# A change to a kernel

A Trainium2 kernel in raw Bass. Each change is traced through the code before it is run; then its result is given, and at the end why.

## The inputs

From the reference program:

~~~python
D_MODEL = 1024
BATCH = 1
SEQ = 256
DEPTH = 1
MOBA_HEADS = 8
MOBA_HEAD_DIM = 64
MOBA_BLOCK = 256
MOBA_TOPK = 3
MOBA_Q_CHUNK = 32
GLA_HEADS = 4
GLA_DK = D_MODEL // 2 // GLA_HEADS
GLA_DV = D_MODEL // GLA_HEADS
GLA_GATE_RANK = 16
GLA_GATE_TAU = 16.0
GLA_CHUNK = 64
T5_BUCKETS = 32
T5_MAX_DIST = 128
D_FF = 4 * D_MODEL
EPS = 1e-6
MOBA_WIDTH = MOBA_HEADS * MOBA_HEAD_DIM
GLA_K_WIDTH = GLA_HEADS * GLA_DK
GLA_V_WIDTH = GLA_HEADS * GLA_DV
IN_SPLIT_SIZES = (MOBA_WIDTH, MOBA_WIDTH, MOBA_WIDTH,
                  GLA_K_WIDTH, GLA_K_WIDTH, GLA_V_WIDTH, GLA_GATE_RANK, GLA_V_WIDTH,
                  D_MODEL, D_MODEL)
IN_SPLIT_POINTS = tuple(sum(IN_SPLIT_SIZES[:i + 1]) for i in range(len(IN_SPLIT_SIZES) - 1))
D_IN = sum(IN_SPLIT_SIZES)
DEPTH_2 = 2
N_EVEN = (DEPTH_2 + 1) // 2
N_ODD = DEPTH_2 // 2
RMS_EPS = 1e-6
LN_EPS = 1e-5
W_A = D_MODEL
CONV_K = 31
A_GROUPS = 8
H_B = 4
DQK_B = D_MODEL // (2 * H_B)
DV_B = D_MODEL // H_B
W_B = H_B * DV_B
def setup_inputs(seed=0):
    out = dict(first_inputs(seed))
    for name, value in second_inputs(seed + 1).items():
        if name != "x":
            out[name + "_2"] = value
    return out
def setup_inputs(seed=0):
    import zlib
    import numpy as np
    out = dict(_drawn_inputs(seed))
    spreads = {}
    factors = {'moba_q_norm_g': 5.94,
     'moba_k_norm_g': 7.471,
     'even_conv_b_2': 3.439,
     'even_gn_b_2': 6.295,
     'even_hn_g_2': 2.911,
     'odd_g_q_2': 8.0,
     'odd_g_kv_2': 4.124}
    for name, (base, spread) in spreads.items():
        noise = np.random.default_rng([zlib.crc32(name.encode()), seed]).standard_normal(out[name].shape)
        drawn = base * np.exp(spread * noise) if base else spread * noise
        out[name] = jnp.asarray(drawn.astype(out[name].dtype))
    for name, factor in factors.items():
        out[name] = (out[name] * factor).astype(out[name].dtype)
    return out
~~~

## The kernel

This version passes the check below. Parts that the changes do not touch are left out, as marked.

~~~python
import math
from contextlib import ExitStack
import concourse.bass as bass
from concourse import mybir
F32 = mybir.dt.float32
F32R = mybir.dt.float32r
I32 = mybir.dt.int32
ALU = mybir.AluOpType
ACT = mybir.ActivationFunctionType
AX = mybir.AxisListType
P = 128
TOK = 256
NT = TOK // P
D = 1024
# ... lines 15 to 34 left out
def program(nc, A, out):
    ctx = ExitStack()
    with ctx:
        def sb(name, shape, dt=F32, c=ctx):
            return c.enter_context(nc.sbuf_tensor(name, shape, dt))
        sems = {}
        def sem(name):
            if name not in sems:
                sems[name] = ctx.enter_context(nc.semaphore(name))
            return sems[name]
        w_in, e_in, o_in = A["w_in"][0], A["even_w_in_2"][0], A["odd_w_in_2"][0]
# ... lines 46 to 65 left out
        for n in range(2):
            chunk(f"bm{n}", A["w_branch_moba"][0], 512 * n, 512, 4, "ym")
            chunk(f"bg{n}", A["w_branch_gla"][0], 512 * n, 512, 8, "yg")
        for part in (range(0, 4), range(4, 8)):
            for n in range(2):
                chunk(f"wo{n}", A["w_out"][0], 512 * n, 512, 8, "mix", part)
        for n in range(8):
            chunk(f"up{n}", A["w_up"][0], 512 * n, 512, 8, "n2")
        for n in range(2):
            chunk(f"dn{n}", A["w_down"][0], 512 * n, 512, 32, "u")
        if STAGES >= 2:
            for name, n0 in [("ea0", 0), ("eg", 7168), ("eb0", 1024), ("ea1", 512), ("eb1", 1536), ("eq", 3072), ("ek", 3584),
# ... lines 78 to 80 left out
            for part in (range(8, 16), range(0, 4), range(4, 8)):
                for n in range(2):
                    chunk(f"ey{n}", A["even_w_out_2"][0], 512 * n, 512, 16, "ey", part)
        if STAGES >= 3:
            ukv, uq = A["odd_w_ukv_2"][0], A["odd_w_uq_2"][0]
# ... lines 86 to 95 left out
            chunk("ofd", A["odd_w_fd_2"][0], 0, 512, 4, "fr")
            for n in range(2):
                chunk(f"oy{n}", A["odd_w_out_2"][0], 512 * n, 512, 12, "oy")
# ... lines 99 to 101 left out
        AUX = [("vec",)] + split_keys("n1", 8) + [("bias",)]
        AUX += [("qkT", w, j) for w in range(2) for j in range(2)]
        AUX += [("glT",), ("qk0", 0), ("qk0", 1)] + [("qk1", p, i) for i in range(2) for p in range(2)]
        AUX += [("gz", 0), ("gz", 1)]
        AUX += [("pt", i) for i in range(6)]
        AUX += [("gqT", 0), ("gqT", 1), ("gkT", 0), ("gkT", 1)]
        AUX += [("pv", 0), ("pv", 1), ("kdt", 0), ("kdt", 1), ("ga", 0), ("ga", 1)]
        AUX += [("kv", j, i) for j in range(3) for i in range(2)]
        AUX += [("o", t, i) for t in range(2) for i in range(2)]
        AUX += split_keys("ym", 4) + split_keys("yg", 8) + split_keys("mix", 8) + split_keys("n2", 8)
        AUX += split_keys("u", 32)
# ... lines 113 to 119 stand in the diff
            AUX += split_keys("eh", 8) + split_keys("ea", 8)
        if STAGES >= 3:
            AUX += split_keys("on", 8) + split_keys("cq", 3) + split_keys("ckv", 2) + [("krT",)]
            AUX += [("dft", g) for g in range(4)] + split_keys("fr", 4) + [("knT", j) for j in range(4)]
            AUX += [("qnT", j) for j in range(4)] + [("qrT", j) for j in range(2)]
            for h in range(8):
                AUX += [("os", h)] + [("opt", h - 1)] * (h >= 1) + [("opv", (h - 3) // 2)] * (h >= 3 and h % 2)
            AUX += [("opt", 7), ("opv", 3)] + split_keys("yd", 4) + split_keys("yc", 8)
        PLACE = {key: i for i, key in enumerate(AUX)}
        SPLITS = {key: i for i, key in enumerate(k for k in AUX if k[0] == "tr")}
        raw = [sb(f"raw{i}", [P, UNIT]) for i in range(RAW)]
# ... lines 131 to 133 left out
        XN = sb("XN", [P, NT, D])
        a_hi, a_lo = sb("a_hi", [P, 8, TOK], F32R), sb("a_lo", [P, 8, TOK], F32R)
        b_hi, b_lo = sb("b_hi", [P, 12, TOK], F32R), sb("b_lo", [P, 12, TOK], F32R)
        ident = sb("ident", [P, P])
# ... lines 138 to 167 left out
        def flat(ap):
            while len(ap.shape) > 2:
                ap = ap.rearrange("p a b -> p (a b)") if len(ap.shape) == 3 else \
                    ap.rearrange("p a b c -> p (a b c)") if len(ap.shape) == 4 else \
                    ap.rearrange("p a b c d -> p (a b c d)")
            return ap
# ... lines 174 to 177 left out
        onehot = flat(GQK[0:33, 0, 0:1])
        ST = [flat(B0[:, :, :]).rearrange("p (h v) -> p h v", h=4),
              flat(B1[:, 0:4]).rearrange("p (h v) -> p h v", h=4),
              flat(B1[:, 4:8]).rearrange("p (h v) -> p h v", h=4)]
        QD = flat(QKN[:, 0]).rearrange("p (h c) -> p h c", h=4)
        KI = flat(QKN[:, 1]).rearrange("p (h c) -> p h c", h=4)
        KD = QKT[:, 0]
        KDT = flat(QKT[:, 1]).rearrange("p (t h d) -> p t h d", t=2, h=4)
        OG = PR[:, 0:2048].rearrange("p (t n) -> p t n", t=2)
        GA = PR[:, 2048:3072].rearrange("p (t h c) -> p t h c", t=2, h=4)
        SGO = flat(PT[:, 0:16]).rearrange("p (t n) -> p t n", t=2)
        YM = GQK[:, 0]
        SG = flat(T[:, :, :, :]).rearrange("p (w t n) -> p w t n", w=2, t=2)
# ... lines 191 to 196 left out
        c3 = ExitStack()
        if STAGES >= 2:
            AV = sb("AV", [P, NT, D], c=c3)
            EQK = sb("EQK", [P, 2, NT, 512], c=c3)
            EQT = sb("EQT", [P, 2, 4, TOK], c=c3)
            EV = sb("EV", [P, NT, 4, 258], c=c3)
            ETMP = sb("ETMP", [P, NT, 512], c=c3)
            WS = sb("WS", [P, 2, D], c=c3)
            SOB = sb("SOB", [P, NT, D], c=c3)
            gng, gnb = sb("gng", [P, D], c=c3), sb("gnb", [P, D], c=c3)
            gates = sb("gates", [P, NT, 2, 2, 4], c=c3)
            gbias = sb("gbias", [P, 16], c=c3)
            rone = sb("rone", [4, 2, TOK], c=c3)
            mcol = sb("mcol", [P, 2, 2, NT, 4], c=c3)
            den = sb("den", [P, 4, 2, NT], c=c3)
# ... lines 212 to 223 stand in the diff
            YTMP = AV
            wcv_in = SOB[0:31, 0]
            FW = SOB[0:31, 1, 0:512].rearrange("p (w c) -> p w c", w=2)
            STEP, PAD = 98, 15
            F_ROWS = ((0, 0, PAD, P - PAD), (0, STEP - PAD, 0, PAD + P - STEP),
                      (1, 0, PAD + P - STEP, STEP - PAD), (1, 2 * STEP - PAD - P, 0, 2 * P - 2 * STEP + PAD))
            I_COLS = ((0, 0, STEP), (STEP, 0, P - STEP), (0, P - STEP, 2 * STEP - P), (2 * STEP - P, 0, TOK - 2 * STEP))
            FROM = (((0, 0),), ((0, 1), (1, 2)), ((1, 3),))
            INTO = (((0, 0), (1, 1)), ((1, 2), (2, 3)))
            def spectrum(b, w):
                return SOB[:, b, 512 * w:512 * w + 512] if b < 2 else junk[:, 512 * w:512 * w + 512]
            BLOCKS = ((0, 0, 0, 0, 256), (0, 1, 256, 128, 128), (1, 0, 0, 0, 128), (1, 1, 128, 0, 256))
            RF, RX = XN[0:4, 0, 0:512].rearrange("p (d t) -> p d t", d=2), XN[0:4, 0, 512:1024].rearrange("p (d t) -> p d t", d=2)
            RG, RM = XN[0:4, 1, 0:512].rearrange("p (d t) -> p d t", d=2), XN[0:4, 1, 512:1024].rearrange("p (d t) -> p d t", d=2)
        c3.close()
# ... lines 239 to 269 left out
        def bank(key):
            return aux[PLACE[key] % 4]
        def aux_wait(e, key):
            i = PLACE[key]
            e.wait_ge(sem(f"aux_ready{i % 4}"), i // 4 + 1)
        def aux_free(ins, key):
            ins.then_inc(sem(f"aux_free{PLACE[key] % 4}"), 1)
        def aux_done(e, key):
            i = PLACE[key]
            e.wait_ge(sem(f"aux_free{i % 4}"), i // 4 + 1)
# ... lines 280 to 327 left out
        def halves(key):
            return bank(key)[:, :].rearrange("p (k t) -> p k t", k=2)
        block = ctx.enter_context(nc.Block())
        @block.sync
        def _(sp):
            for n in range(2):
                cs = slice(512 * n, 512 * n + 512)
                sp.dma_start(H[:, :, cs], A["x"][0].rearrange("(t p) d -> p t d", p=P)[:, :, cs]
# ... lines 336 to 349 left out
        def _(pool):
            chain = Chain(pool, "pool_chain")
            pool.memset(vec_in[:, :], 0.0).then_inc(sem("vec_zero"), 1)
            chain(pool.memset(ident[:, :], 0.0))
            pool.affine_select(out=ident[:, :], in_=ident[:, :], compare_op=ALU.not_equal, fill=1.0, base=0,
                               pattern=[[-1, P]], channel_multiplier=1).then_inc(sem("ident"), 1)
            pool.wait_ge(sem("vec_zero"), 1)
            chain(pool.memset(t5x[:, :], NEG))
            pool.dma_start(t5x[0:32, :], A["t5_bias"]).then_inc(sem("t5_in"), 16)
            pool.dma_start(onehot, A["onehot"]).then_inc(sem("t5_in"), 16)
            pool.dma_start(gup[:, :], A["gla_gate_up"][0]).then_inc(sem("gup_in"), 16)
            for name, key in VEC_LOADS[1::2]:
                r, n = VEC_ROWS[name]
                pool.dma_start(vec_in[r:r + n, :], A[key][0].rearrange("(r c) -> r c", c=P)).then_inc(sem("vec_in_pool"), 16)
            aux_done(pool, ("bias",))
            pool.dma_start(A["skew"][:, 0], bias_rows).then_inc(sem("bias_out"), 16)
            pool.wait_ge(sem("bias_out"), 16)
            one = bass.AP(tensor=A["skew"].tensor, offset=A["skew"].offset, ap=[[512 * P, 8], [0, P - 1], [1, 384]])
            pool.dma_start(A["skew"][:, 1:P, 0:384], one).then_inc(sem("skew_out"), 16)
            pool.wait_ge(sem("skew_out"), 16)
            for a in range(2):
                src = bass.AP(tensor=A["skew"].tensor, offset=A["skew"].offset + 512 * P * a + P - 1,
                              ap=[[511, P], [1024 * P, 4], [1, TOK]])
                pool.dma_start(B1[:, 4 * a:4 * a + 4], src).then_inc(sem("bias_in"), 16)
            for t in range(NT):
                aux_done(pool, ("ga", t))
                chain(pool.affine_select(out=GA[:, t], in_=GA[:, t], compare_op=ALU.is_ge, fill=0.0, base=0,
                                         pattern=[[0, 4], [1, P]], channel_multiplier=-1))
                pool.memset(GA[0:64, t, :, 64:128], 0.0).then_inc(sem("ga_masked"), 1)
# ... lines 379 to 385 stand in the diff
                    pool.dma_start(FW[:, :, P * a:P * a + P], rows[0:31, :, 0:P]).then_inc(sem("wcv_in"), 16)
                for j, (_, p0, r0, n) in enumerate(F_ROWS):
# ... lines 388 to 401 stand in the diff
                        v = DW[:, h, d].rearrange("p (b c) -> p b c", b=3)[:, 0:3:2]
                        pool.affine_select(out=v, in_=v, compare_op=ALU.is_ge, fill=0.0, base=0,
                                           pattern=[[0, 2], [1 - 2 * d, P]], channel_multiplier=2 * d - 1
                                           ).then_inc(sem("dw_masked"), 1)
                aux_wait(pool, ("num", 3, 1, 1))
                pool.dma_start(post_g, A["even_g_post_2"][0].partition_broadcast(P)).then_inc(sem("post_in"), 16)
            if STAGES >= 3:
                pool.wait_ge(sem("h_out"), 2 * NT)
                pool.dma_start(pos_i[:, :], A["positions_2"][0].rearrange("(t p) -> p t", p=P),
                               allow_slow_non_contiguous=True).then_inc(sem("pos_in"), 16)
                pool.dma_start(invf[:, :], A["inv_freq"].partition_broadcast(P)).then_inc(sem("pos_in"), 16)
                pool.dma_start(dft_s[:, :], A["dft_s"].rearrange("(t p) n -> p t n", p=P)).then_inc(sem("dft_in"), 16)
                pool.dma_start(dft_c[:, :], A["dft_c"].rearrange("a p n -> p a n")).then_inc(sem("dft_in"), 16)
                pool.dma_start(post2[:, :], A["odd_g_post_2"][0].partition_broadcast(P)).then_inc(sem("post_in"), 16)
        @block.scalar
        def _(act):
            chain = Chain(act, "act_chain")
            at = [0]
# ... lines 420 to 424 left out
            def pump(c, ahead=SPLIT - 1):
                last = min(CH[CI[c]]["units"][-1] + ahead, len(UN) - 1)
                while at[0] <= last:
                    u = at[0]
                    act.wait_ge(sem(f"raw_in{u % RAW}"), 16 * (u // RAW + 1))
                    if u >= SPLIT:
                        act.wait_ge(sem("units_used"), u - SPLIT + 1)
                    act.activation(w_view(whi[u % SPLIT], u), w_view(raw[u % RAW], u), ACT.Copy
                                   ).then_inc(sem("hi_done"), 1)
                    at[0] += 1
            def split_hi(name, ks, g=None):
                for j in range(ks[0] // 2, (ks[-1] + 2) // 2):
                    key = ("tr", name, j)
                    aux_wait(act, key)
                    for i in range(min(2, ks[-1] + 1 - 2 * j)):
                        hi = act_tile(name, 2 * j + i)[0]
                        if g is None:
                            ins = act.activation(hi, halves(key)[:, i], ACT.Copy)
                        else:
                            ins = act.activation(hi, halves(key)[:, i], ACT.Copy, scale=g(2 * j + i))
                    ins.then_inc(sem("hi_split"), 1)
            def rstd(ap, n, eps=0):
                use("natural_log_exp_and_others")
                chain(act.activation(ap, ap, ACT.Ln, scale=1.0 / n, bias=epsc[0:ap.shape[0], eps:eps + 1]))
                return act.activation(ap, ap, ACT.Exp, scale=-0.5)
# ... lines 450 to 458 left out
            def copy_out(c, dst, t, func=ACT.Copy, scale=1.0):
# ... lines 460 to 462 left out
                acc_free(act.activation(dst, acc_of(c, t), func, scale=scale), c)
            act.wait_ge(sem("vec_zero"), 1)
            for name, key in VEC_LOADS[0::2]:
                r, n = VEC_ROWS[name]
                act.dma_start(vec_in[r:r + n, :], A[key][0].rearrange("(r c) -> r c", c=P)).then_inc(sem("vec_in"), 16)
            for name, key in (("mq", "moba_q_norm_g"), ("mk", "moba_k_norm_g")):
                r = VEC_ROWS[name][0]
                for i in range(2):
                    act.dma_start(vec_in[r:r + 1, 64 * i:64 * i + 64], A[key]).then_inc(sem("vec_in"), 16)
# ... lines 472 to 474 left out
            aux_done(act, ("vec",))
# ... lines 476 to 480 left out
            for w, c in enumerate(("mq", "mk")):
                pump(c)
                for t in range(NT):
                    acc_wait(act, c, t)
                    act.activation(QKN[:, w, t], acc_of(c, t), ACT.Square, scale=rms(0, t)).then_inc(sem("q_square"), 1)
                act.wait_ge(sem("q_sum"), 2 * w + 2)
                rstd(flat(qst[:, w]), 64).then_inc(sem("q_rstd"), 1)
# ... lines 488 to 496 left out
            aux_wait(act, ("glT",))
# ... lines 498 to 509 left out
            for j in range(2):
                aux_wait(act, ("gz", j))
# ... lines 512 to 522 left out
            act.activation(T4, T3, ACT.Exp, scale=-1.0 / 16).then_inc(sem("g_exp"), 1)
            act.wait_ge(sem("g_rest"), 1)
            act.activation(T2, T2, ACT.Exp, scale=1.0 / 16).then_inc(sem("g_exp"), 1)
# ... lines 526 to 528 left out
            for i in range(6):
                aux_wait(act, ("pt", i))
# ... lines 531 to 534 left out
            for t in range(NT):
                aux_wait(act, ("kdt", t))
                aux_free(act.activation(flat(KDT[:, t]), bank(("kdt", t))[:, :], ACT.Copy), ("kdt", t))
            for t in range(NT):
                aux_wait(act, ("ga", t))
# ... lines 540 to 544 left out
            for t in range(NT):
                for i in range(2):
                    aux_wait(act, ("o", t, i))
# ... lines 548 to 554 left out
            rstd(flat(gst[:, :]), 256).then_inc(sem("g_rstd"), 1)
# ... lines 556 to 579 left out
            for n in range(9):
                if n < 8:
                    pump(f"up{n}")
                    for t in range(NT):
                        copy_out(f"up{n}", RL[:, n % 2, t], t, ACT.Relu, rms(1, t))
# ... lines 585 to 588 left out
            if STAGES >= 2:
# ... lines 590 to 614 left out
                for t in range(NT):
                    copy_out("ea0", AV[:, t, 0:512], t, scale=rms(2, t))
                pump("eb0")
                use("natural_log_exp_and_others")
                aux_wait(act, ("gat", 1))
                chain(act.activation(flat(RX), bank(("gat", 1))[0:4, :], ACT.Abs))
                chain(act.activation(flat(RX), flat(RX), ACT.Exp, scale=-1.0))
                act.activation(flat(RX), flat(RX), ACT.Ln, bias=epsc[0:4, 2:3]).then_inc(sem("eg_ln"), 1)
                for t in range(NT):
                    copy_out("eb0", ETMP[:, t], t, ACT.Sigmoid, rms(2, t))
                for n in range(2):
                    key = ("ws", 0, n)
                    aux_wait(act, key)
                    aux_free(act.activation(WS[:, 0, 512 * n:512 * n + 512], bank(key)[:, :], ACT.Copy, scale=64.0), key)
                for n in range(2):
                    key = ("ws", 1, n)
                    aux_wait(act, key)
# ... lines 632 to 642 stand in the diff
                    copy_out("eb1", ETMP[:, t], t, ACT.Sigmoid, rms(2, t))
# ... lines 644 to 660 stand in the diff
                def turned_heads(w):
                    for j in range(2):
                        aux_wait(act, ("eqT", w, j))
                        aux_free(act.activation(EQT[:, w, 2 * j:2 * j + 2], halves(("eqT", w, j)), ACT.Copy,
                                                scale=(1.0, 128.0 ** -0.5)[w]), ("eqT", w, j))
                def group_rstd(i):
                    act.wait_ge(sem("bn_done"), i + 1)
                    rstd(bag[:, 8 * i:8 * i + 8, 1], 1, eps=1).then_inc(sem("bn_rstd"), 1)
                def conv_silu(i):
                    use("silu_and_others")
                    for t in range(NT):
# ... lines 672 to 674 left out
                def numerators(h):
                    act.wait_ge(sem("den"), h + 1)
                    for t in range(NT):
                        aux_free(act.activation(HM[:, t, 256 * h:256 * h + 256], bank(("num", h, 0, t))[:, 0:256],
                                                ACT.Copy, scale=den[:, h, 0, t:t + 1]), ("num", h, 0, t))
# ... lines 680 to 693 left out
                for t in range(NT):
                    copy_out("ev0", EV[:, t, 0:2, 0:256], t, scale=rms(2, t))
# ... lines 696 to 698 left out
                for t in range(NT):
                    copy_out("ev1", EV[:, t, 2:4, 0:256], t, scale=rms(2, t))
# ... lines 701 to 705 left out
                for t in range(NT):
                    aux_done(act, ("num", 3, 1, t))
# ... lines 708 to 712 left out
                rstd(flat(est[:, :]), 256).then_inc(sem("h_rstd"), 1)
# ... lines 714 to 726 left out
            if STAGES >= 3:
# ... lines 728 to 730 left out
                for w, (c, n) in enumerate((("oq", 384), ("okv", 256))):
                    pump(c)
                    for t in range(NT):
                        acc_wait(act, c, t)
                        act.activation(junk[:, 512 * t:512 * t + n], acc_of(c, t)[:, 0:n], ACT.Square, scale=rms(3, t),
                                       accum_out=cst[:, w, t:t + 1])
                        if w == 1:
                            act.activation(KR0[:, t], acc_of(c, t)[:, 256:320], ACT.Copy, scale=rms(3, t))
                        ins = act.activation(XN[:, t, 384 * w:384 * w + n], acc_of(c, t)[:, 0:n], ACT.Copy,
                                             scale=rms(3, t))
# ... lines 741 to 759 left out
                def keys(n):
                    pump(f"oc{n}")
                    for t in range(NT):
                        acc_wait(act, f"oc{n}", t)
                        act.activation(KN[:, t, 2 * n:2 * n + 2],
                                       acc_of(f"oc{n}", t).rearrange("p (h w d) -> p h w d", h=2, w=2)[:, :, 0],
                                       ACT.Copy, scale=cst[:, 1, t:t + 1]).then_inc(sem("kn_copied"), 1)
                gate("oz0", lambda t: SZC[:, t, 0:512])
                for g in range(4):
                    aux_wait(act, ("dft", g))
# ... lines 770 to 781 left out
                for j in range(4):
                    aux_wait(act, ("qnT", j))
                    aux_free(act.activation(QNT[:, 2 * j:2 * j + 2], halves(("qnT", j)), ACT.Copy, scale=192.0 ** -0.5),
                             ("qnT", j))
                for j in range(2):
                    aux_wait(act, ("qrT", j))
# ... lines 788 to 791 left out
                def exponentials(h):
                    aux_wait(act, ("os", h))
# ... lines 794 to 798 left out
                def turned(h):
                    aux_wait(act, ("opt", h))
# ... lines 801 to 810 left out
        def _(dve):
            chain = Chain(dve, "dve_chain")
            at = [0]
            def pump(c, ahead=SPLIT - 1, between=None):
                last = min(CH[CI[c]]["units"][-1] + ahead, len(UN) - 1)
                while at[0] <= last:
                    u = at[0]
                    at[0] += 1
                    if u not in BY_POOL:
                        lo_part(dve, u).then_inc(sem("lo_done"), 1)
                        if between:
                            between()
            def split_lo(name, ks, g=None):
                for j in range(ks[0] // 2, (ks[-1] + 2) // 2):
                    key = ("tr", name, j)
                    aux_wait(dve, key)
# ... lines 827 to 846 left out
            aux_wait(dve, ("vec",))
# ... lines 848 to 852 left out
            aux_wait(dve, ("bias",))
# ... lines 854 to 869 left out
            for w in range(2):
                for j in range(2):
                    key = ("qkT", w, j)
                    aux_wait(dve, key)
# ... lines 874 to 877 left out
            for p in range(2):
                key = ("qk0", p)
                aux_wait(dve, key)
# ... lines 881 to 885 left out
            for i in range(2):
                for p in range(2):
                    key = ("qk1", p, i)
                    hs = slice(4 * p + 2 * i, 4 * p + 2 * i + 2)
                    aux_wait(dve, key)
# ... lines 891 to 906 left out
            dve.tensor_tensor_scan(flat(T3), rmask[:, :], flat(T2), 0.0, ALU.mult, ALU.add).then_inc(sem("g_cum"), 1)
# ... lines 908 to 913 left out
            dve.reciprocal(flat(pst[:, 2]), flat(pst[:, 1])).then_inc(sem("p_recip"), 1)
            dve.wait_ge(sem("g_exp"), 1)
            chain(dve.tensor_copy(edl[:, :, :], T1.rearrange("p h (j e) -> p h j e", e=64)[:, :, :, 63]))
            for j in range(2):
                hs = slice(2 * j, 2 * j + 2)
                aux_wait(dve, ("gqT", j))
# ... lines 920 to 922 left out
            for j in range(2):
                hs = slice(2 * j, 2 * j + 2)
                aux_wait(dve, ("gkT", j))
# ... lines 926 to 931 left out
            for t in range(NT):
                aux_wait(dve, ("pv", t))
# ... lines 934 to 938 left out
            for j in range(3):
                for i in range(2):
                    key = ("kv", j, i)
                    aux_wait(dve, key)
# ... lines 943 to 967 left out
            for n in range(2):
                cs = slice(512 * n, 512 * n + 512)
                pump(f"bm{n}")
                for t in range(NT):
                    acc_done(dve, f"gm{n}", t)
                    acc_wait(dve, f"bm{n}", t)
                    acc_free(dve.tensor_tensor(MX[:, t, cs], acc_of(f"bm{n}", t), SG[:, 0, t, cs], ALU.mult), f"bm{n}")
# ... lines 975 to 977 left out
                for t in range(NT):
                    acc_done(dve, f"gg{n}", t)
                    acc_wait(dve, f"bg{n}", t)
                    acc_free(dve.tensor_tensor(MTMP, acc_of(f"bg{n}", t), SG[:, 1, t, cs], ALU.mult), f"bg{n}")
                    acc_done(dve, f"bg{n}", t)
                    acc_done(dve, f"bm{n}", t)
                    ins = dve.tensor_tensor(MX[:, t, cs], MX[:, t, cs], MTMP, ALU.add)
# ... lines 985 to 1011 left out
            if STAGES >= 2:
# ... lines 1013 to 1021 left out
                for t in range(NT):
                    acc_wait(dve, "eg", t)
                    for d in range(2):
                        ins = dve.scalar_tensor_tensor(out=gates[:, t, :, d],
# ... lines 1026 to 1028 left out
                                                       op0=ALU.mult, op1=ALU.add)
# ... lines 1030 to 1032 left out
                ins = dve.tensor_scalar(flat(RF), bank(("gat", 1))[0:4, :], 0.0, None, ALU.min)
                aux_free(ins, ("gat", 1))
                aux_done(dve, ("gat", 1))
                chain(dve.tensor_tensor(flat(RF), flat(RF), flat(RX), ALU.subtract))
                dve.tensor_tensor_scan(RX[:, 0], rone[:, 0], RF[:, 0], 0.0, ALU.mult, ALU.add)
                chain(dve.tensor_tensor_scan(RX[:, 1, ::-1], rone[:, 0], RF[:, 1, ::-1], 0.0, ALU.mult, ALU.add))
                aux_wait(dve, ("gat", 0))
                aux_free(dve.tensor_tensor(flat(RG), bank(("gat", 0))[0:4, :], flat(RX), ALU.subtract), ("gat", 0))
                aux_done(dve, ("gat", 0))
                dve.tensor_tensor_scan(RM[:, 0], RG[:, 0], rone[:, 1], 0.0, ALU.max, ALU.add)
                chain(dve.tensor_tensor_scan(RM[:, 1, ::-1], RG[:, 1, ::-1], rone[:, 1], 0.0, ALU.max, ALU.add))
                dve.tensor_tensor(flat(RF), flat(RX), flat(RM), ALU.add).then_inc(sem("m_rows"), 1)
                def gate_values(n):
                    cs = slice(512 * n, 512 * n + 512)
                    for t in range(NT):
                        acc_done(dve, f"ea{n}", t)
# ... lines 1049 to 1062 stand in the diff
                    for t in range(NT):
                        key = ("cvT", n, t)
                        aux_wait(dve, key)
                        aux_free(dve.tensor_tensor(AV[:, t, cs], bank(key)[:, :], cvb[:, cs], ALU.add), key)
                def group_stats(i):
                    for t in range(NT):
                        aux_done(dve, ("cvT", i, t))
                        for g in range(4):
                            ins = dve.bn_stats(bst[:, 8 * i + 4 * t + g], AV[:, t, P * (4 * i + g):P * (4 * i + g + 1)])
                    chain(ins)
                    for g in range(8):
                        ins = dve.bn_aggr(bag[:, 8 * i + g], bst[:, 8 * i + g])
                    ins.then_inc(sem("bn_done"), 1)
                def group_norm(i):
                    dve.wait_ge(sem("gn_in"), 32)
                    dve.wait_ge(sem("bn_rstd"), i + 1)
                    cs = slice(512 * i, 512 * i + 512)
# ... lines 1080 to 1084 left out
                    for t in range(NT):
                        ins = dve.tensor_tensor(AV[:, t, cs], AV[:, t, cs], gng[:, cs], ALU.mult)
                    chain(ins)
                    for t in range(NT):
                        dve.tensor_tensor(AV[:, t, cs], AV[:, t, cs], gnb[:, cs], ALU.add).then_inc(sem("gn_out"), 1)
                def conv_out(i):
                    cs = slice(512 * i, 512 * i + 512)
                    for t in range(NT):
                        acc_done(dve, f"ez{i}", t)
                        dve.wait_ge(sem("gn_silu"), 2 * i + t + 1)
                        dve.tensor_tensor(AV[:, t, cs], XN[:, t, cs], SZA[:, t, cs], ALU.mult
                                          ).then_inc(sem("ya_ready"), 1)
                def denominators(h):
                    banks = [(d, t) for d in range(2) for t in range(NT)]
                    for d, t in banks:
                        aux_wait(dve, ("num", h, d, t))
                        ins = dve.tensor_tensor(den[:, h, d, t:t + 1], bank(("num", h, d, t))[:, 256:257],
                                                mcol[:, 1, d, t, h:h + 1], ALU.max)
                    chain(ins)
                    for d, t in banks:
                        one = den[:, h, d, t:t + 1]
                        ins = dve.scalar_tensor_tensor(out=one, in0=bank(("num", h, d, t))[:, 256:257], scalar=-1.0,
# ... lines 1107 to 1110 left out
                    for t in range(NT):
                        dve.wait_ge(sem("den"), h + 1)
                        aux_done(dve, ("num", h, 0, t))
                        hs = HM[:, t, 256 * h:256 * h + 256]
                        aux_free(dve.scalar_tensor_tensor(out=hs, in0=bank(("num", h, 1, t))[:, 0:256],
                                                          scalar=den[:, h, 1, t:t + 1], in1=hs,
                                                          op0=ALU.mult, op1=ALU.add), ("num", h, 1, t))
                def gate_product(n):
                    cs = slice(512 * n, 512 * n + 512)
                    for t in range(NT):
                        acc_done(dve, f"eo{n}", t)
                        acc_done(dve, f"ew{n}", t)
                        ins = dve.tensor_tensor(SOB[:, t, cs], SOB[:, t, cs], ETMP[:, t], ALU.mult)
                        ins.then_inc(sem("etmp_used"), 1)
                def heads_gated(n):
                    dve.wait_ge(sem("h_rstd"), 1)
                    dve.wait_ge(sem("etmp_used"), 2 * n + 2)
                    for t in range(NT):
                        for h in (2 * n, 2 * n + 1):
                            hs = slice(256 * h, 256 * h + 256)
                            ins = dve.scalar_tensor_tensor(out=HM[:, t, hs], in0=HM[:, t, hs], scalar=est[:, t, h:h + 1],
                                                           in1=SOB[:, t, hs], op0=ALU.mult, op1=ALU.mult)
# ... lines 1133 to 1138 stand in the diff
                aux_wait(dve, ("mcol",))
                dve.tensor_scalar(flat(mcol[:, 0]), bank(("mcol",))[:, 0:16], -1.0, None, ALU.mult)
                aux_free(dve.tensor_copy(flat(mcol[:, 1]), bank(("mcol",))[:, 16:32]), ("mcol",))
# ... lines 1142 to 1150 stand in the diff
                group_norm(0)
                pump("ev0", 3)
                group_stats(1)
                pump("ev1", 2)
                for h in range(4):
                    key = ("kq", h)
                    aux_wait(dve, key)
                    dve.wait_ge(sem("dw_masked"), 2 * h + 2)
                    for d, st, o, a, n in BLOCKS:
                        ins = dve.tensor_tensor(DW[:, h, d, o:o + n], DW[:, h, d, o:o + n],
                                                halves(key)[:, st, a:a + n], ALU.mult)
                    aux_free(ins, key)
# ... lines 1163 to 1184 left out
                def times_gain(c, n, i, g, tmp):
                    if n == 0:
                        dve.wait_ge(sem("post_in"), 16 * (i + 1))
                    for t in range(NT):
                        dve.wait_ge(sem("y_squared"), 4 * i + 2 * n + t + 1)
                        cs = slice(512 * n, 512 * n + 512)
                        acc_free(dve.tensor_tensor(tmp[:, t, cs], acc_of(f"{c}{n}", t), g[:, cs], ALU.mult), f"{c}{n}")
                def add_normed(c, i, tmp):
                    dve.wait_ge(sem("y_rstd"), i + 1)
                    for n in range(2):
                        cs = slice(512 * n, 512 * n + 512)
                        for t in range(NT):
                            acc_done(dve, f"{c}{n}", t)
                            dve.scalar_tensor_tensor(out=H[:, t, cs], in0=tmp[:, t, cs], scalar=yrms[:, i, t:t + 1],
                                                     in1=H[:, t, cs], op0=ALU.mult, op1=ALU.add
# ... lines 1200 to 1204 left out
            if STAGES >= 3:
# ... lines 1206 to 1215 left out
                for w in range(2):
                    k, a = flat(turns[:, w]), flat(ang[:, :])
                    chain(dve.tensor_scalar(k, a, 1.0 / (2 * math.pi), 0.25 * w, ALU.mult, ALU.add))
                    chain(dve.tensor_scalar(k, k, magic, magic, ALU.add, ALU.subtract))
                    u = flat(trig[:, w])
                    chain(dve.scalar_tensor_tensor(out=u, in0=k, scalar=-C1, in1=a, op0=ALU.mult, op1=ALU.add))
                    chain(dve.scalar_tensor_tensor(out=u, in0=k, scalar=-C2, in1=u, op0=ALU.mult, op1=ALU.add))
                    chain(dve.scalar_tensor_tensor(out=u, in0=k, scalar=-C3, in1=u, op0=ALU.mult, op1=ALU.add))
                    chain(dve.tensor_scalar(k, u, 0.5 * math.pi * w, 3.1415925, ALU.add, ALU.min))
# ... lines 1225 to 1256 left out
                def key_tiles(j):
                    aux_wait(dve, ("knT", j))
                    aux_free(dve.tensor_copy(KNT[:, 2 * j:2 * j + 2], halves(("knT", j))), ("knT", j))
                pump("oz0")
                aux_wait(dve, ("krT",))
# ... lines 1262 to 1289 left out
                def heads_out(p):
                    key = ("opv", p)
                    aux_wait(dve, key)
# ... lines 1293 to 1299 left out
                for h in range(8):
                    aux_wait(dve, ("os", h))
                    dve.tensor_reduce(omx[:, h], halves(("os", h)), AX.X, ALU.max, negate=True).then_inc(sem("o_max"), 1)
# ... lines 1303 to 1317 left out
        def _(pe):
# ... lines 1319 to 1348 left out
            def take(key):
                assert AUX[order[0]] == key, (AUX[order[0]], key)
                i = order[0]
                order[0] += 1
                if i >= 4:
                    pe.wait_ge(sem(f"aux_free{i % 4}"), i // 4)
                return aux[i % 4]
            def give(ins, key):
                ins.then_inc(sem(f"aux_ready{PLACE[key] % 4}"), 1)
# ... lines 1358 to 1367 left out
            pe.wait_ge(sem("ident"), 1)
# ... lines 1369 to 1405 left out
            def logits(out_ap, p, hp, t, ns):
                rows = slice(64 * p, 64 * p + 64)
# ... lines 1408 to 1480 left out
            for j in range(3):
                rows = slice(64 * (j % 2), 64 * (j % 2) + 64)
# ... lines 1483 to 1492 left out
            for t in range(NT):
                pe.wait_ge(sem("ga_masked"), t + 1)
                for i in range(2):
                    b = take(("o", t, i))
                    for h in (2 * i, 2 * i + 1):
                        cs = slice(TOK * (h % 2), TOK * (h % 2) + TOK)
                        ins = pe.matmul(b[:, cs], GA[:, t, h], GV[:, t, 256 * h:256 * h + 256], start=True, stop=False,
                                        skip_group_check=True)
                        for j in (2 * t, 2 * t + 1):
# ... lines 1502 to 1504 left out
                            ins = pe.matmul(b[r0:r0 + 64, cs], QD[:, h, 64 * j:64 * j + 64], ST[j - 1][:, h],
                                            start=False, stop=True, skip_group_check=True)
                    give(ins, ("o", t, i))
            product("gm0")
            for t in range(NT):
                aux_done(pe, ("pv", t))
# ... lines 1511 to 1551 left out
            if STAGES >= 2:
# ... lines 1553 to 1560 left out
                for k in range(2):
                    b = take(("gat", k))
                    for d in range(2):
                        for t in range(NT):
                            ins = pe.transpose(b[0:4, TOK * d + P * t:TOK * d + P * t + P], gates[:, t, k, d], ident[:, :])
                    give(ins, ("gat", k))
                pe.wait_ge(sem("wcv_in"), 48)
                for w in range(2):
                    for n in range(2):
                        b = take(("ws", w, n))
                        give(pe.matmul(b[:, :], FW[:, w, 1::2],
                                       wcv_in[:, 512 * n:512 * n + 512], start=True, stop=True), ("ws", w, n))
                product("ea1")
                def transformed(n):
                    pe.wait_ge(sem("u_gated"), 2 * n + 2)
                    for i in range(3):
                        b = take(("fx", n, i))
                        for t, j in FROM[i]:
                            ins = pe.matmul(b[:, :], FT[:, j, 1::2], AV[:, t, 512 * n:512 * n + 512],
# ... lines 1580 to 1598 stand in the diff
                for g, R in enumerate((RG, RF)):
                    for d in range(2):
                        for t in range(NT):
# ... lines 1602 to 1611 stand in the diff
                def turn_heads(w, c):
                    for t in range(NT):
                        acc_done(pe, c, t)
                    for j in range(2):
                        b = take(("eqT", w, j))
                        for i in range(2):
                            for t in range(NT):
                                k = 2 * j + i
                                ins = pe.transpose(b[:, TOK * i + P * t:TOK * i + P * t + P],
                                                   EQK[:, w, t, P * k:P * k + P], ident[:, :])
                        give(ins, ("eqT", w, j))
                turn_heads(0, "eq")
# ... lines 1624 to 1627 left out
                for w in range(2):
                    for j in range(2):
                        aux_done(pe, ("eqT", w, j))
                for h in range(4):
                    b = take(("kq", h))
                    for st in range(NT):
                        ins = pe.matmul(b[:, TOK * st:TOK * st + TOK], EQT[:, 1, h, P * st:P * st + P], EQT[:, 0, h],
                                        start=True, stop=True)
                    give(ins, ("kq", h))
                product("ev1", 2, 4)
                pe.wait_ge(sem("even_consts"), 1)
                def numerators(h):
                    for t in range(NT):
                        acc_done(pe, f"ev{h // 2}", t)
                    aux_done(pe, ("kq", h))
                    for d in range(2):
                        for t in range(NT):
                            b = take(("num", h, d, t))
                            src = {(0, 0): [(0, 0)], (0, 1): [(1, 0), (2, 1)], (1, 0): [(0, 0), (1, 1)],
                                   (1, 1): [(2, 1)]}[d, t]
                            for i, (blk, st) in enumerate(src):
                                ins = pe.matmul(b[:, 0:257], DW[:, h, d, P * blk:P * blk + P], EV[:, st, h, 0:257],
                                                start=i == 0, stop=i == len(src) - 1)
                            give(ins, ("num", h, d, t))
# ... lines 1652 to 1671 left out
            if STAGES >= 3:
                def turn_pairs(key, src):
                    b = take(key)
                    for i in range(2):
                        for t in range(NT):
                            ins = pe.transpose(b[:, TOK * i + P * t:TOK * i + P * t + P], src(i, t), ident[:, :])
                    give(ins, key)
# ... lines 1679 to 1759 left out
                for h in range(8):
                    b = take(("os", h))
                    rows = slice(64 * (h % 2), 64 * (h % 2) + 64)
# ... lines 1763 to 1803 left out
def kernel(**inputs):
# ... lines 1805 to 1810 left out
    A = {name: nc.dram_tensor("in_" + name, a.shape, mybir.dt.from_np(a.dtype), kind="ExternalInput").ap()
         for name, a in arrays.items()}
    A["skew"] = nc.dram_tensor("skew", (8, P, 512), F32, kind="Internal").ap()
# ... lines 1814 to 1817 left out
~~~

## The check

Each version is built for the chip and then run in the instruction-level simulator with its race detector on. The run must end, and the outputs must be finite and agree with the reference within bounds. A version can fail by a data race, a semaphore race, a deadlock, NaN or inf, wrong values, a read of memory that it has not written, or a refusal by the build. The simulator fills memory that was never written with NaN and refuses most reads of bytes that still belong to an earlier tile. The race detector takes semaphore waits and drains, with what follows from them, as order. Queue order serves between TensorE's matmuls and transposes, except in the row-tile case below; on another engine it does not order a compute instruction's write after an earlier compute instruction's read, whatever the distance. It also counts as data races, when nothing orders them, two engines on one PSUM bank and 32-partition quadrant, reads included; two matmuls from different row tiles of one tiling mode into one bank and quadrant; and two Pool instructions in which different Q7 cores both read or both write the same 16 partitions, the cores being counted from each operand's start partition. A wait on an engine's compute instruction covers its earlier compute instructions. Most reads of SBUF or PSUM bytes last written under another tensor's name are refused, padding included.

## Change 1, to the kernel above

~~~diff
--- before.py
+++ after.py
@@ -113,7 +113,7 @@
         if STAGES >= 2:
             AUX += split_keys("en", 8) + [("gat", 0), ("gat", 1)] + [("ws", w, n) for w in range(2) for n in range(2)]
             AUX += [("fx", 0, b) for b in range(3)] + [("cvT", 0, t) for t in range(NT)] + [("mcol",)]
-            AUX += [("mb", h) for h in range(4)] + [("fx", 1, b) for b in range(3)]
+            AUX += [("fx", 1, b) for b in range(3)]
             AUX += [("eqT", 0, j) for j in range(2)] + [("cvT", 1, t) for t in range(NT)] + [("eqT", 1, j) for j in range(2)]
             AUX += [("kq", h) for h in range(4)]
             AUX += [("num", h, d, t) for h in range(4) for d in range(2) for t in range(2)]
@@ -212,12 +212,13 @@
             est = sb("est", [P, NT, 4], c=c3)
             bst, bag = sb("bst", [P, 16, 6], c=c3), sb("bag", [P, 16, 2], c=c3)
             FT = sb("FT", [P, 4, 2 * P], c=c3)
-            FI = sb("FI", [P, 2, 4, P], c=c3)
+            FI = sb("FI", [P, 4, P], c=c3)
             cvb = sb("cvb", [P, D], c=c3)
             c3w = ExitStack()
             DW = sb("DW", [P, 4, 2, 384], c=c3w)
             c3w.close()
             e_hi, e_lo = sb("e_hi", [P, 4, TOK], F32R, c=c3), sb("e_lo", [P, 4, TOK], F32R, c=c3)
+            MB = flat(EQT[:, :, :, :]).rearrange("p (h d t) -> p h d t", h=4, d=2)
             HM = flat(EQK[:, :, :, :]).rearrange("p (t n) -> p t n", t=NT)
             SZA = flat(EQT[:, :, :, :]).rearrange("p (t n) -> p t n", t=NT)
             post_g = flat(EV[:, 0])[:, 0:D]
@@ -379,7 +380,7 @@
             if STAGES >= 2:
                 pool.wait_ge(sem("units_used"), CH[CI["dn0"]]["units"][0] + 1)
                 chain(pool.memset(FT[:, :, :], 0.0))
-                chain(pool.memset(FI[:, :, :, :], 0.0))
+                chain(pool.memset(FI[:, :, :], 0.0))
                 pool.dma_start(wcv_in, A["even_conv_w_2"][0]).then_inc(sem("wcv_in"), 16)
                 rows = A["dft_s"].rearrange("n (a c) -> n a c", a=2)
                 for a in range(2):
@@ -388,14 +389,26 @@
                     pool.dma_start(FT[p0:p0 + n, j].rearrange("p (a c) -> p a c", a=2), rows[r0:r0 + n, :, 0:P]).then_inc(sem("ft_in"), 16)
                 odd = A["dft_s"].rearrange("(f two) (a c) -> f two a c", two=2, a=2)
                 for j, (p0, m0, n) in enumerate(I_COLS):
-                    for w in range(2):
-                        for a in range(2):
-                            pool.dma_start(FI[64 * a:64 * a + 64, w, j, p0:p0 + n], odd[0:64, 1, (a + w) % 2, m0:m0 + n]
-                                           ).then_inc(sem("fi_in"), 16)
+                    for a in range(2):
+                        pool.dma_start(FI[64 * a:64 * a + 64, j, p0:p0 + n], odd[0:64, 1, a, m0:m0 + n]
+                                       ).then_inc(sem("fi_in"), 16)
                 pool.dma_start(gbias[:, :], A["even_b_gate_2"][0].partition_broadcast(P)).then_inc(sem("gbias_in"), 16)
                 pool.dma_start(cvb[:, :], A["even_conv_b_2"][0].partition_broadcast(P)).then_inc(sem("cvb_in"), 16)
                 pool.dma_start(gng[:, :], A["even_gn_g_2"][0].partition_broadcast(P)).then_inc(sem("gn_in"), 16)
                 pool.dma_start(gnb[:, :], A["even_gn_b_2"][0].partition_broadcast(P)).then_inc(sem("gn_in"), 16)
+                def swap_halves(n):
+                    for b in range(3):
+                        aux_done(pool, ("fx", n, b))
+                        for a in range(2):
+                            own, other = slice(64 * a, 64 * a + 64), slice(64 - 64 * a, 128 - 64 * a)
+                            pool.dma_start(spectrum(b, 1)[other], spectrum(b, 0)[own]).then_inc(sem(f"swapped{b}"), 16)
+                swap_halves(0)
+                swap_halves(1)
+                pool.wait_ge(sem("m_rows"), 1)
+                pool.dma_start(A["skew"][0, 0:4], flat(RM)).then_inc(sem("rm_out"), 16)
+                pool.wait_ge(sem("rm_out"), 16)
+                rows = bass.AP(tensor=A["skew"].tensor, offset=A["skew"].offset, ap=[[0, P], [512, 4], [1, 512]])
+                pool.dma_start(MB.rearrange("p h d t -> p h (d t)"), rows).then_inc(sem("mb_in"), 16)
                 for h in range(4):
                     pool.wait_ge(sem("dw_exp"), h + 1)
                     for d in range(2):
@@ -632,11 +645,20 @@
                     for a in range(2):
                         rows = slice(64 * a, 64 * a + 64)
                         ins = act.activation(WS[rows, 1, 512 * n:512 * n + 512], bank(key)[rows, :], ACT.Copy,
-                                             scale=(-64.0, 64.0)[a])
+                                             scale=(64.0, -64.0)[a])
                     aux_free(ins, key)
                 pump("ea1")
                 for t in range(NT):
                     copy_out("ea1", AV[:, t, 512:1024], t, scale=rms(2, t))
+                def spectra_out(n):
+                    if n == 1:
+                        aux_done(act, ("cvT", 0, 0))
+                        aux_done(act, ("cvT", 0, 1))
+                    for b in range(3):
+                        key = ("fx", n, b)
+                        aux_wait(act, key)
+                        aux_free(act.activation(spectrum(b, 0), bank(key)[:, :], ACT.Copy), key)
+                spectra_out(0)
                 pump("eb1")
                 for t in range(NT):
                     act.wait_ge(sem("u_gated"), t + 1)
@@ -644,17 +666,17 @@
                 aux_done(act, ("mcol",))
                 use("natural_log_exp_and_others")
                 act.activation(flat(mcol[:, 1]), flat(mcol[:, 1]), ACT.Exp, scale=-1.0).then_inc(sem("clamp"), 1)
+                act.wait_ge(sem("mb_in"), 16)
                 for h in range(4):
-                    aux_wait(act, ("mb", h))
                     for d, st, o, a, n in BLOCKS:
-                        ins = act.activation(DW[:, h, d, o:o + n], halves(("mb", h))[:, d, a:a + n], ACT.Relu,
+                        ins = act.activation(DW[:, h, d, o:o + n], MB[:, h, d, a:a + n], ACT.Relu,
                                              bias=mcol[:, 0, d, st, h:h + 1])
-                    aux_free(ins, ("mb", h))
-                    aux_done(act, ("mb", h))
+                    chain(ins)
                     act.activation(flat(DW[:, h]), flat(DW[:, h]), ACT.Exp, scale=-1.0).then_inc(sem("dw_exp"), 1)
                 pump("eq")
                 for t in range(NT):
                     copy_out("eq", EQK[:, 0, t], t, scale=rms(2, t))
+                spectra_out(1)
                 pump("ek")
                 for t in range(NT):
                     copy_out("ek", EQK[:, 1, t], t, scale=rms(2, t))
@@ -1049,14 +1071,17 @@
                         acc_done(dve, f"eb{n}", t)
                         dve.tensor_tensor(AV[:, t, cs], AV[:, t, cs], ETMP[:, t], ALU.mult).then_inc(sem("u_gated"), 1)
                 def filtered(n):
+                    cs = slice(512 * n, 512 * n + 512)
                     for w in range(2):
                         aux_done(dve, ("ws", w, n))
                     for b in range(3):
-                        key = ("fx", n, b)
-                        aux_wait(dve, key)
+                        dve.wait_ge(sem(f"swapped{b}"), 32 * (n + 1))
                         for w in range(2):
-                            ins = dve.tensor_tensor(spectrum(b, w), bank(key)[:, :], WS[:, w, 512 * n:512 * n + 512], ALU.mult)
-                        aux_free(ins, key)
+                            ins = dve.tensor_tensor(spectrum(b, w), spectrum(b, w), WS[:, w, cs], ALU.mult)
+                    chain(ins)
+                    for b in range(3):
+                        dve.tensor_tensor(spectrum(b, 0), spectrum(b, 0), spectrum(b, 1), ALU.add
+                                          ).then_inc(sem("filtered"), 1)
                 def conv_rows(n):
                     dve.wait_ge(sem("cvb_in"), 16)
                     cs = slice(512 * n, 512 * n + 512)
@@ -1133,6 +1158,7 @@
                     ins.then_inc(sem("yh_ready"), 1)
                 gate_values(0)
                 pump("ea1")
+                pump("eb1", 1)
                 filtered(0)
                 pump("eb1", 3)
                 conv_rows(0)
@@ -1142,9 +1168,8 @@
                 pump("eb1")
                 gate_values(1)
                 group_stats(0)
-                pump("eq", 3)
+                pump("eq")
                 filtered(1)
-                pump("eq")
                 pump("ek", 3)
                 conv_rows(1)
                 pump("ek")
@@ -1580,19 +1605,16 @@
                                             start=j != 2, stop=j != 1)
                         give(ins, ("fx", n, i))
                 def convolved(n):
-                    for i in range(3):
-                        aux_done(pe, ("fx", n, i))
+                    pe.wait_ge(sem("filtered"), 3 * n + 3)
                     for t in range(NT):
                         b = take(("cvT", n, t))
                         for i, j in INTO[t]:
-                            for w in range(2):
-                                ins = pe.matmul(b[:, :], FI[:, w, j], spectrum(i, w), start=(j % 2, w) == (0, 0),
-                                                stop=(j % 2, w) == (1, 1))
+                            ins = pe.matmul(b[:, :], FI[:, j], spectrum(i, 0), start=j % 2 == 0, stop=j % 2 == 1)
                         give(ins, ("cvT", n, t))
                 pe.wait_ge(sem("ft_in"), 64)
                 transformed(0)
                 product("eb1")
-                pe.wait_ge(sem("fi_in"), 256)
+                pe.wait_ge(sem("fi_in"), 128)
                 convolved(0)
                 pe.wait_ge(sem("m_rows"), 1)
                 b = take(("mcol",))
@@ -1602,10 +1624,6 @@
                             o = 4 * (4 * g + 2 * d + t)
                             ins = pe.transpose(b[:, o:o + 4], R[:, d, P * t:P * t + P], ident[0:4, 0:4])
                 give(ins, ("mcol",))
-                for h in range(4):
-                    b = take(("mb", h))
-                    give(pe.matmul(b[:, :], ident[0:4, h:h + 1].to_broadcast([4, P]), flat(RM), start=True, stop=True),
-                         ("mb", h))
                 product("eq")
                 transformed(1)
                 product("ek")
~~~

### Trace

1. The hunks in diff order:
   - `AUX` drops four `("mb", h)` keys.
   - `FI` loses its `w` axis. `MB` is a [P, 4, 2, 256] view of `EQT`.
   - Pool memset shape of `FI`.
   - Pool: 8 `fi_in` DMAs; `swap_halves(0)` and `swap_halves(1)` (semaphores `swapped0..2`); then the `m_rows` wait, a DMA of `RM` to `skew`, and a broadcast DMA into `MB` (`rm_out`, `mb_in`).
   - ACT: signs of `WS[., 1]`; `spectra_out(n)` copies the `fx` banks to `spectrum(b, 0)`; `mb_in` wait; `DW` is read from `MB`; `spectra_out(1)` after the `eq` copies.
   - DVE: `filtered` works in SBUF and increments `filtered`; pump order changes.
   - PE: `convolved` waits on `filtered`, uses one matmul per block, waits `fi_in` 128, and drops the `mb` matmuls.

2. `AUX` order. PE takes `gat` 0 and 1, `ws` four times, `fx` 0 (three), `cvT` 0 (two), `mcol`, then `transformed(1)` takes `fx` 1 (three). The list has `("mcol",)` followed directly by `("fx", 1, b)`. Removing exactly four keys lowers later places by 4 and leaves `i % 4` unchanged, so banks keep their numbers. The assertion in `take` holds over the printed takes.

3. `FI` and `fi_in`. `I_COLS` has 4 entries and `a` takes 2 values: 8 DMAs × 16 = 128, equal to the new wait. For `INTO[0] = ((0, 0), (1, 1))`, j=0 has start and j=1 has stop; for `INTO[1] = ((1, 2), (2, 3))`, j=2 has start and j=3 has stop. One group per bank closes properly.

4. Shapes of the new DMAs. `flat(RM)` is [4, 512] and `A["skew"][0, 0:4]` is [4, 512]. `rows` is [128, 4, 512] and `MB` rearranged is [128, 4, 512], 2048 elements per partition, which is the size of `EQT` (2·4·256). The source repeats with step 0, which the Trainium skill ("DMA: Bandwidth & Descriptors") allows for a source. The bytes stay under the name `EQT`.

5. First spectra. Does ACT overwrite `wcv_in` or `FW` in `SOB` while PE still reads them? `spectra_out(0)` does `aux_wait(act, key)` for `("fx", 0, b)`, and PE issues all four `ws` matmuls before that take, so the wait covers them. The Pool DMA writing `spectrum(b, 1)` waits `aux_done(pool, ("fx", 0, b))`, incremented by the ACT copy itself. Thus source and destination are both ordered.

6. `filtered(0)`. Two swaps per block give `swapped{b}` = 32, the DVE wait `32 * (n + 1)`. The in-place multiply of `spectrum(b, 0)` follows the completed DMA reads. `chain(ins)` stands between multiplies and adds; three increments meet `3 * n + 3` = 3 on PE. Does DVE hang at `pump("eb1", 1)` ahead of it? That pump needs high parts from ACT and PE's use of units; ACT reaches `pump("eb1")` after `spectra_out(0)`, which needs only `fx` 0, and PE issues those before `product("eb1")`. No cycle is visible there; the body of `lo_part` is left out.

7. Reuse for n=1. `spectra_out(1)` first does `aux_done(act, ("cvT", 0, 0))` and the same for 1. Those banks are freed by DVE after PE's `convolved(0)`, which waited `filtered` 3. PE reads of `spectrum(b, 0)` and DVE reads of `spectrum(b, 1)` are therefore finished before ACT rewrites, and Pool follows ACT by `aux_done` on `("fx", 1, b)`. Data order is sound once these instructions can be reached.

8. Can Pool reach `mb_in`? Its stream is
   `swap_halves(0)`
   `swap_halves(1)`
   `pool.wait_ge(sem("m_rows"), 1)`
   then the `rm_out` DMA and wait, then the DMA that does `.then_inc(sem("mb_in"), 16)`. Inside `swap_halves(1)`, at b=0, stands `aux_done(pool, ("fx", 1, 0))`. It expands to `e.wait_ge(sem(f"aux_free{i % 4}"), i // 4 + 1)`: each key in that bank adds one increment, so the count is reached only when `("fx", 1, 0)` itself has been freed. The take/free order admits no earlier substitute, since PE takes the next key of that bank only after this one is freed.

9. Who frees `("fx", 1, 0)`? The old DVE `aux_free(ins, key)` in `filtered` is removed. The only remaining one is ACT's, in `spectra_out(1)`. Its place on ACT is after
   `act.wait_ge(sem("mb_in"), 16)`,
   the four-head `DW` loop, `pump("eq")` and the `eq` copies. ACT arrives at the `mb_in` wait with the semaphore at 0, because the single DMA that raises it is the Pool one from step 8.

10. Running it: after n=0, Pool has issued six swap DMAs and stands at the `("fx", 1, 0)` free. ACT finishes `eb1`, does the `mcol` exponent, and stands at `mb_in` ≥ 16. Pool needs ACT's `spectra_out(1)`, and ACT needs Pool's later DMA. Queue waits block what follows on both engines. Could another engine break it? DVE `filtered(1)` waits `swapped0` ≥ 64 and frees nothing of `fx`. PE can at most fill banks: `product("eq")` fills accumulators that ACT will not drain. No increment from DVE or PE touches either semaphore, so the cycle is closed for every schedule.

11. Remaining places. The `skew` write after the earlier bias reads, and `XN` being overwritten by later ACT work, come after the blocked point and are never met. In the `DW` loop `chain(ins)` would order the `MB` reads before the exponential and before `turned_heads` writes `EQT`. The swapped-half signs (64, -64) affect values only, and no output is reached.

12. Weighing: steps 5 to 7 find the accesses before the stall ordered, and the shapes give the builder no evident ground for refusal. The Pool/ACT wait cycle of steps 8 to 10 does not depend on timing. The forecast is that the run stops with Pool on the free of `("fx", 1, 0)` and ACT on `mb_in`.

Verdict before the run: it deadlocks (chance of passing: 2 in 100).

### Result

The version deadlocked.

~~~text
DeadlockException: Deadlock detected!
simulate(): machine quiescent with 21 timeline(s) still parked — deadlock:
  core 0 I-1532: parked on SemWait { wait: SyncWait { sync_type: semaphore, id: 135, ant_name: Some("mb_in"), wait_mode: sem_ge_imm, wait_value: Some(16), wait_reg: None }, receive_overhead_ns: 8 }
  core 0 I-2986: parked on SemWait { wait: SyncWait { sync_type: semaphore, id: 148, ant_name: Some("hi_done"), wait_mode: sem_ge_imm, wait_value: Some(159), wait_reg: None }, receive_overhead_ns: 7 }
[cut]
~~~

## Trying a fix

Steps 8 to 10 found this: I-1532 is ACT parked on `mb_in` for 16. The wait on `hi_done` for 159 is likely its consequence; the message is cut. Pool must issue the `MB` DMA before `swap_halves(1)`, whose copies need ACT past that wait.

~~~diff
--- before.py
+++ after.py
@@ -404,5 +404,4 @@
                             pool.dma_start(spectrum(b, 1)[other], spectrum(b, 0)[own]).then_inc(sem(f"swapped{b}"), 16)
                 swap_halves(0)
-                swap_halves(1)
                 pool.wait_ge(sem("m_rows"), 1)
                 pool.dma_start(A["skew"][0, 0:4], flat(RM)).then_inc(sem("rm_out"), 16)
@@ -410,4 +409,5 @@
                 rows = bass.AP(tensor=A["skew"].tensor, offset=A["skew"].offset, ap=[[0, P], [512, 4], [1, 512]])
                 pool.dma_start(MB.rearrange("p h d t -> p h (d t)"), rows).then_inc(sem("mb_in"), 16)
+                swap_halves(1)
                 for h in range(4):
                     pool.wait_ge(sem("dw_exp"), h + 1)
~~~

`m_rows` comes from DVE before `gate_values(0)`, so Pool reaches `mb_in` without ACT's second spectra. ACT then fills `DW`, copies `eq` and frees the `fx` 1 banks, which releases `swap_halves(1)`; the `dw_masked` counts are awaited by DVE only after `filtered(1)`. The remaining risk is a second fault in what the stall hid: the earlier writing of `EQT`, the reuse of `skew` and `junk`, or left-out pump bounds. The printed waits order these, so passing is likely. Chance of passing: 83 in 100.

The patched version passed the check.

The run confirms that the reordered Pool stream ends and passes the simulator; it was not run on a chip. This cures the fault and adds no wait. The `dw_masked` loop still stands behind `swap_halves(1)`, as it did in the change. The forecast's "The printed waits order these" is too wide: the earlier use of `EQT`'s bytes and of `junk` lies partly in left-out lines, and no wait on `bias_in`, which would order the earlier reads of `skew`, is printed.

## Why change 1 failed

This is a cure by order. The deciding rule comes from the code: each engine's stream stops at an unmet wait, and here both increments lay behind the other engine's wait. The kernel before the change had no such cycle: DVE's `filtered` freed the `fx` banks, and the `mb` rows came from PE matmuls. A chip executing the failing streams would hang too (not run).

The trace in hindsight. One sentence of step 10 is false as written: it says that no increment from DVE or PE touches either semaphore. DVE's free of `("gat", 0)`, 12 places before `("fx", 1, 0)` in `AUX`, raises the same `aux_free` semaphore. That increment is already counted in the threshold, as step 8 says, so the cycle stands. Steps 8 to 10 decided it; the message confirms the ACT side, and Pool's side rests on the code. Step 6 left `lo_part` open, as its body is left out. The patched version's pass settles that for the simulator, with the shapes, the `fi_in` count of 8 × 16 = 128 and the reuse order of step 7, since those lines are the same there.

To carry over. When work moves onto an engine's queue and both waits on and feeds another engine, list both queues in order and check that no awaited increment stands behind a wait that the first queue satisfies only later, directly or through other queues.
